# A change to a kernel

A Trainium2 kernel in raw Bass. Each change is traced through the code before it is run; then its result is given, and at the end why.

## The inputs

From the reference program:

~~~python
D_MODEL = 1024
BATCH = 1
SEQ = 512
DEPTH = 1
HEAD_DIM = 64
FOX_HEADS = 8
SB_HEADS = 4
POOL_GROUPS = 4
POOL_WINDOWS = (2, 4, 8, 16)
POOL_GROUP_DIM = 64
FOX_W = FOX_HEADS * HEAD_DIM
SB_W = SB_HEADS * HEAD_DIM
POOL_W = POOL_GROUPS * POOL_GROUP_DIM
D_MIX = FOX_W + POOL_W + SB_W
Q_BLOCK = 128
EPS = 1e-6
NEG = -1e30
IN_SPLITS = (
    FOX_W, FOX_W, FOX_W, FOX_W,
    FOX_HEADS,
    POOL_W, POOL_W,
    SB_W, SB_W, SB_W, SB_W,
)
D_IN = sum(IN_SPLITS)
DEPTH_2 = 2
N_A_LAYERS = DEPTH_2 // 2
N_B_LAYERS = DEPTH_2 - N_A_LAYERS
M_HEADS = 4
M_DV = D_MODEL // M_HEADS
M_DK = M_DV // 2
M_CHUNK = 64
GATE_CAP = 15.0
M_QK_W = M_HEADS * M_DK
M_V_W = M_HEADS * M_DV
M_IN_COLS = 2 * M_QK_W + 2 * M_V_W + 2 * M_HEADS
M_SPLITS = [M_QK_W, 2 * M_QK_W, 2 * M_QK_W + M_V_W, 2 * M_QK_W + 2 * M_V_W, 2 * M_QK_W + 2 * M_V_W + M_HEADS]
A_HEAD_DIM = 64
A_Q_HEADS = D_MODEL // A_HEAD_DIM
A_KV_HEADS = 4
A_GROUP = A_Q_HEADS // A_KV_HEADS
WINDOW = 128
PLE_DIM = 256
def setup_inputs(seed=0):
    out = dict(first_inputs(seed))
    for name, value in second_inputs(seed + 1).items():
        if name != "x":
            out[name + "_2"] = value
    return out
def setup_inputs(seed=0):
    import zlib
    import numpy as np
    out = dict(_drawn_inputs(seed))
    spreads = {}
    factors = {'norm_g': 4.388,
     'q_norm_g': 31.036,
     'k_norm_g': 26.308,
     'pool_scale': 22.882,
     'a_b_igate_2': 200.0,
     'a_head_norm_g_2': 200.0,
     'kv_b_2': 8.0,
     'b_b_q_2': 47.857,
     'b_sinks_2': 8.0,
     'b_b_o_2': 4.247,
     'ple_b_gate_2': 8.0,
     'a_b_fgate_2': 8.0}
    for name, (base, spread) in spreads.items():
        noise = np.random.default_rng([zlib.crc32(name.encode()), seed]).standard_normal(out[name].shape)
        drawn = base * np.exp(spread * noise) if base else spread * noise
        out[name] = __import__('jax').numpy.asarray(drawn.astype(out[name].dtype))
    for name, factor in factors.items():
        out[name] = (out[name] * factor).astype(out[name].dtype)
    return out
~~~

## The kernel

This version passes the check below. Parts that the changes do not touch are left out, as marked.

~~~python
from contextlib import ExitStack
import numpy as np
import concourse.bass as bass
from concourse import mybir
F32 = mybir.dt.float32
F32R = mybir.dt.float32r
I32 = mybir.dt.int32
BF16 = mybir.dt.bfloat16
ACT = mybir.ActivationFunctionType
ALU = mybir.AluOpType
P = 128
T = 512
NT = T // P
D = 1024
KD = D // P
D_FF = 4 * D
HALF_FF = D_FF // 2 // P
HD = 64
FOX_HEADS, SB_HEADS, POOL_GROUPS = 8, 4, 4
M_HEADS, M_DK, M_DV = 4, 128, 256
Q_HEADS = 16
POOL_WINDOWS = (2, 4, 8, 16)
PAD = POOL_WINDOWS[-1]
ROPE_DIM, ROPE_THETA = 16, 500000.0
# ... lines 25 to 31 left out
ACC = 4
PACKED_AT = {0: 0, 1: T, 3: T + 3 * P, 2: 2 * T}
# ... lines 34 to 44 left out
    def __init__(self, first, tiles, per_tile, act_before, dve_before, reader):
        self.first, self.tiles, self.per_tile, self.reader = first, tiles, per_tile, reader
        self.blocks = int(tiles * per_tile)
        self.last = first + self.blocks
        self.act_before, self.dve_before = act_before, dve_before
        self.before = act_before if reader == "act" else dve_before
# ... lines 51 to 62 left out
    half = ROPE_DIM // 2
# ... lines 64 to 90 left out
    at, cols = {}, []
    for name, a in parts.items():
        a = np.asarray(a, np.float32)
        at[name] = (sum(x.shape[1] for x in cols), a.shape[1])
        cols.append(a)
    return at, np.ascontiguousarray(np.concatenate(cols, 1))
CONST_AT, CONSTANTS = constant_columns()
# ... lines 98 to 102 left out
PARAM_AT = {}
for _name, _width in PARAM_WIDTHS:
    PARAM_AT[_name] = (sum(w for _, w in PARAM_AT.values()), _width)
N_PARAMS = sum(w for _, w in PARAM_WIDTHS)
Q_ORDER = [(2 * g + half) * 4 + j for g in range(2) for j in range(4) for half in range(2)]
# ... lines 108 to 121 left out
def early(i, n):
    return isinstance(i, int) and i < n
def build(nc, x, weights, constants, params, positions, ple_in, out):
    with ExitStack() as ctx:
        def sb(name, shape, dt=F32, where=ctx):
            return where.enter_context(nc.sbuf_tensor(name, shape, dt))
        def sem(name):
            return ctx.enter_context(nc.semaphore(name))
        X = sb("X", [P, KD, T])
# ... lines 131 to 135 left out
        CONST = sb("CONST", [P, CONSTANTS.shape[1]])
        PARAM = sb("PARAM", [P, N_PARAMS])
        SUM, SQSUM = sb("SUM", [P, T]), sb("SQSUM", [P, T])
        SQ = sb("SQ", [P, 2, T])
        MEAN, RSTD = sb("MEAN", [P, T]), sb("RSTD", [P, T])
# ... lines 141 to 152 stand in the diff
            PX = sb("PX", [P, 2, PAD + T], F32, part)
            V1 = sb("V1", [P, NT, 6, P], F32, part)
            with ExitStack() as sub:
                POS_I = sb("POS_I", [1, T], I32, sub)
                POS_F = sb("POS_F", [1, T], F32, sub)
                ANG, TURN = sb("ANG", [P, T], F32, sub), sb("TURN", [P, T], F32, sub)
# ... lines 159 to 172 stand in the diff
                ATT = sb("ATT", [P, 2, PACKED], F32, sub)
                SP_T = sb("SP_T", [P, 2, PACKED], F32, sub)
        with ExitStack() as part:
            MQK = sb("MQK", [P, 8, T], F32, part)
# ... lines 177 to 179 left out
            DEC = sb("DEC", [P, M_HEADS, PACKED], F32, part)
            STATS = sb("STATS", [P, M_HEADS, NT, 6], F32, part)
            AGGR = sb("AGGR", [P, M_HEADS, NT, 2], F32, part)
            with ExitStack() as sub:
                MG = sb("MG", [36, 3, T], F32, sub)
                ROWS = sb("ROWS", [M_HEADS, 4, T], F32, sub)
        with ExitStack() as part:
# ... lines 187 to 193 stand in the diff
            H_hi = sb("H_hi", [P, HALF_FF, T], F32R, part)
            H_lo = sb("H_lo", [P, HALF_FF, T], F32R, part)
            RELU = sb("RELU", [P, 2, T], F32, part)
            with ExitStack() as sub:
                SQR = sb("SQR", [P, 2, T], F32, sub)
# ... lines 199 to 202 left out
        PS = ctx.enter_context(nc.psum_tensor("PS", [P, 8, T], F32))
        def const(name, width=None, row=slice(None), skip=0):
            at, full = CONST_AT[name]
            return CONST[row, at + skip:at + skip + (width or full)]
        def param(name, i=0, rows=slice(None)):
            at = PARAM_AT[name][0]
# ... lines 209 to 224 left out
        centred, normed, x_ready = sem("centred"), sem("normed"), sem("x_ready")
        act_own, dve_own = sem("act_own"), sem("dve_own")
# ... lines 227 to 233 stand in the diff
        proj_part = sem("proj_part")
        pos_float, pos_wide = sem("pos_float"), sem("pos_wide")
        angle_ready, angle_done = sem("angle_ready"), sem("angle_done")
        qk_sq, qk_ms, qk_sd, qk_normed = sem("qk_sq"), sem("qk_ms"), sem("qk_sd"), sem("qk_normed")
        fox_soft, fox_rows, fox_gates_in = sem("fox_soft"), sem("fox_rows"), sem("fox_gates_in")
        pooled, pool_done = sem("pooled"), sem("pool_done")
        sb_scored, sb_soft, sb_sp1, sb_sp, sb_summed, sb_att, sb_weighed = (
            sem("sb_" + n) for n in ("scored", "soft", "sp1", "sp", "summed", "att", "weighed"))
        m_tanh, m_capped, m_soft, m_log_f, m_shifted, m_rows, m_cols_turned, m_cols = (
            sem("m_" + n) for n in ("tanh", "capped", "soft", "log_f", "shifted", "rows", "cols_turned", "cols"))
        m_spread, m_dec, m_scored, m_w, m_weighed, m_den_read, m_var, m_sd, m_normed, m_turned = (
            sem("m_" + n) for n in ("spread", "dec", "scored", "w", "weighed", "den_read", "var", "sd", "normed", "turned"))
# ... lines 246 to 253 stand in the diff
                self.sink_in = sem(name + "_sink_in")
# ... lines 255 to 274 stand in the diff
            return flat[:, 0:PACKED] if j is None else flat[:, PACKED_AT[j] + skip:PACKED_AT[j] + T - j * P]
        def packed(buffer, slot, j=None, skip=0, width=None):
            if j is None:
                return buffer[:, slot, :]
            at = PACKED_AT[j] + skip
# ... lines 280 to 284 left out
        TURNED_BANK = [0, 1, 2, 4, 5, 3, 6, 7]
        def mixed1(k):
            return QK[:, k, :] if not isinstance(k, int) or k < 4 else G1[:, k, :]
        H2F = MQK[:].rearrange("p a t -> p (a t)").rearrange("p (h i c) -> p h i c", h=M_HEADS, i=NT)
        class Own:
            def __init__(self, eng, s):
                self.eng, self.s, self.n = eng, s, 0
                self.loop, self.start, self.per = None, 0, 0
# ... lines 293 to 295 left out
            def wait(self):
                n = self.n
                if self.loop is not None:
                    n = self.start + (self.n - self.start) + self.loop * self.per
                self.eng.wait_ge(self.s, n)
            def enter(self, loop, per):
                self.loop, self.start, self.per = loop, self.n, per
            def leave(self, rounds):
                assert self.n - self.start == self.per, (self.n - self.start, self.per)
                self.n = self.start + rounds * self.per
                self.loop = None
        A_STAGE = {n: i for i, n in enumerate(["norm", "mixed1", "x1", "mixed2", "ln0", "ln1", "ple0", "mixed3",
                                               "ln2", "ln3"])}
# ... lines 309 to 348 left out
        def _(pe):
# ... lines 350 to 401 left out
            def turn_values(phase, at):
                ph = PLAN[phase]
                def turn(i):
# ... lines 405 to 407 left out
                    for t in range(NT):
                        mm = pe.transpose(PS[:, beside_bank(i), t * P:t * P + P], SQ[:, i % 2, t * P:t * P + P],
# ... lines 410 to 415 left out
            def norm_columns(source, at):
                for t in range(NT):
                    mm = pe.matmul(PS[:, 5, at + t:at + t + 1], source[:, t * P:t * P + P], const("mean", 1), start=True,
# ... lines 419 to 428 left out
            def head_norm(i):
# ... lines 430 to 432 left out
                if i >= 2:
# ... lines 434 to 503 stand in the diff
                    at = PARAM_AT["w_pool"][0] + c * P
                    pe.matmul(PS[:, 6 + c, :], PARAM[:, at:at + P], POOLED[:, c, :], start=True,
                              stop=True).then_inc(pool_done, 1)
            def stick_scores(h):
                if h == 1:
                    pe.wait_ge(mix_ready, KD + FOX_HEADS // 2)
                elif h >= 2:
                    pe.wait_ge(sb_att, h - 1)
                for j in range(NT):
                    mm = pe.matmul(packed_scores(h, j), SBK[:, h // 2, j * P:j * P + P], SBQ[:, h, j * P:T],
                                   start=j != 3, stop=True, skip_group_check=True)
                mm.then_inc(sb_scored, 1)
            def stick_breaking():
                def sums(h, tiles=range(NT)):
                    pe.wait_ge(sb_sp, NT * (h + 1))
                    for j in tiles:
# ... lines 520 to 524 left out
                        mm = pe.matmul(packed_scores(h, j)[:, 0:P], IDENT_B[:], BEFORE_B[:], start=False, stop=True,
# ... lines 526 to 528 left out
                def gate(i):
                    ph = PLAN["late1"]
                    slot = (ph.first + i) % W_SLOTS
                    pe.wait_ge(w_lo, ph.first + i + 1)
                    if i:
                        pe.wait_ge(by_act, ph.before + i)
                    for k in range(KD):
                        w = slice(k * P, k * P + P)
                        pe.matmul(PS[:, 7, :], W_hi[:, slot, w], A_hi[:, k, :], start=k == 0, stop=False)
                        pe.matmul(PS[:, 7, :], W_lo[:, slot, w], A_hi[:, k, :], start=False, stop=False)
                        done = pe.matmul(PS[:, 7, :], W_hi[:, slot, w], A_lo[:, k, :], start=False, stop=k == KD - 1)
                    done.then_inc(block_done, 1)
                def weigh(h):
                    c, half = h // 2, slice(h % 2 * HD, h % 2 * HD + HD)
                    pe.wait_ge(sb_att, h + 1)
                    for j in range(NT):
# ... lines 545 to 551 stand in the diff
                weigh(0)
                stick_scores(2)
                sums(1, range(1, NT))
                gate(0)
# ... lines 556 to 564 left out
            def memory_columns():
                pe.wait_ge(v_ready, 14)
                pe.wait_ge(m_rows, 1)
                for t in range(NT):
                    for r in range(2):
                        mm = pe.transpose(PS[:, 6, (t * 2 + r) * M_HEADS:(t * 2 + r + 1) * M_HEADS],
# ... lines 571 to 586 left out
                def scores(h):
                    if h:
                        pe.wait_ge(m_w, h)
                    for j in range(NT):
                        mm = pe.matmul(packed_scores(1, j), MQK[:, 2 * h + 1, j * P:j * P + P], MQK[:, 2 * h, j * P:T],
                                       start=j != 3, stop=True, skip_group_check=True)
                    mm.then_inc(m_scored, 1)
# ... lines 594 to 634 left out
            def project(l, i):
# ... lines 636 to 643 left out
                for k in range(2):
# ... lines 645 to 648 left out
                    mm = pe.matmul(PS[:, i % ACC, :], W_hi[:, slot, w], P_lo[:, k, :], start=False, stop=k == 1)
# ... lines 650 to 669 left out
            from_a("sbpool1", "norm")
# ... lines 671 to 687 stand in the diff
            from_a("qk2", "x1")
# ... lines 689 to 695 left out
            pe.wait_ge(mix_ready, 2 * KD + WOVEN)
# ... lines 697 to 702 left out
            def turn_behind_rope(i):
                pe.wait_ge(roped, 10)
# ... lines 705 to 720 stand in the diff
            embed(1)
        @block.scalar
        def _(act):
            own = Own(act, act_own)
            held, tables = [0], [8]
            def sums(phase, step):
                ph = PLAN[phase]
                def tile(i, j):
                    act.wait_ge(block_done, (i + 1) * int(ph.per_tile) + ph.first)
# ... lines 730 to 734 left out
            def hold():
                at = held[0] = held[0] % 8 + 1
                act.activation(HOLD_ACT[:, at:at + 1], HOLD_ACT[:, 0:1], ACT.Copy)
            def load_table(func):
                at = tables[0] = tables[0] + 1
# ... lines 740 to 789 left out
            def values(at_v, bias=False):
                def step(i, bank, at):
                    if i >= 2:
                        act.wait_ge(turned, at_v + i - 1)
                    if bias:
                        act.activation(SQ[:, i % 2, :], bank, ACT.Identity, bias=param("b_v", i)).then_inc(by_act, 1)
                    else:
                        act.activation(SQ[:, i % 2, :], bank, ACT.Copy).then_inc(by_act, 1)
                return step
            def into(dst, func, bias=None):
                def step(i, bank, at):
# ... lines 801 to 851 stand in the diff
                    own(act.activation(z, z, ACT.Exp, scale=-1.0))
                    own.wait()
                    act.activation(z, z, ACT.Ln, bias=1.0).then_inc(sb_soft, 1)
# ... lines 855 to 960 left out
            def embed(l):
# ... lines 962 to 971 left out
                for i in range(KD):
                    if l == 0:
                        split(X[:, i, :], i, "ple0", embedded, i + 1)
                    else:
                        act.wait_ge(embedded, KD + i + 1)
                        act.dma_start(out[i], X[:, i, :]).then_inc(out_done, 16)
            def rope(i, bank, at):
                if i >= 2:
                    act.wait_ge(roped, i - 1)
                act.activation(RAWQ[:, i % 2, :], bank, ACT.Identity, bias=param("b_rope", i)).then_inc(by_act, 1)
            first_norm()
            sums("qk1", fox_qk)
# ... lines 984 to 1008 stand in the diff
                split(X[:, k, :], k, 2, by_dve, PLAN["out1"].before + k + 1)
            sums("gates2", memory_gates)
            sums("qk2", into(lambda i: MQK[:, 2 * i if i < M_HEADS else 2 * (i - M_HEADS) + 1, :], ACT.Copy))
            sums("v2", values(6))
# ... lines 1013 to 1018 left out
            mlp(0)
# ... lines 1020 to 1037 stand in the diff
            embed(1)
            act.wait_ge(out_done, 16 * KD)
        @block.vector
        def _(dve):
            own = Own(dve, dve_own)
            def low_part(k, stage_at, source):
                dve.wait_ge(a_hi, k + (stage_at + 1))
                dve.tensor_tensor(A_lo[:, k, :], source, A_hi[:, k, :].bitcast(F32), ALU.subtract).then_inc(a_lo, 1)
            def prepare():
                dve.memset(MEAN[:], 1.0)
# ... lines 1048 to 1053 stand in the diff
                dve.wait_ge(zeroed, 1)
            def angles():
# ... lines 1056 to 1092 left out
                    dve.tensor_scalar(RSTD[:, t * P:t * P + P], const("ident"), SMALL[:, 48 + t:49 + t], None,
                                      ALU.mult).then_inc(diag_ready, 1)
# ... lines 1095 to 1127 left out
            def fox_qk():
                for i in range(8):
                    dve.wait_ge(qk_sd, i + 1)
                    own(dve.reciprocal(MIX[:, i % 2, :], MIX[:, i % 2, :]))
                    own.wait()
                    g = GK[:, 0:1] if i < 4 else param("k_norm_g")
                    dve.scalar_tensor_tensor(out=QK[:, i, :], in0=QK[:, i, :], scalar=g, in1=MIX[:, i % 2, :],
                                             op0=ALU.mult, op1=ALU.mult).then_inc(qk_normed, 1)
            def store_values(at_v, n, dst):
# ... lines 1137 to 1195 stand in the diff
                own(dve.memset(WIN[:, :, 0:PAD], 0.0))
                for c in range(2):
                    src, dst = PX[:, c, :], 0
                    steps = POOL_WINDOWS[2 * c + 1].bit_length() - 1
                    for s in range(steps):
                        rows = slice(HD, P) if s == steps - 1 else slice(0, P)
                        own.wait()
# ... lines 1203 to 1233 left out
                def mix(c):
                    dve.wait_ge(sb_weighed, 2 * c + 2)
                    dve.wait_ge(late_gates, 1)
                    dve.tensor_tensor(mixed1(6 + c), PS[:, 6 + c, :], G1[:, 6 + c, :], ALU.mult).then_inc(mix_ready, 1)
# ... lines 1238 to 1386 left out
                def mix(f):
                    dve.wait_ge(m_turned, f + 1)
                    mix_slot(f, 24)
                    dve.scalar_tensor_tensor(out=MIX[:, f % 2, :], in0=PS[:, TURNED_BANK[f], :], scalar=param("head_g", f),
                                             in1=O2[:, f, :], op0=ALU.mult, op1=ALU.mult).then_inc(mix_ready, 1)
# ... lines 1392 to 1407 left out
            def rope():
                ph = PLAN["rope3"]
                for i in range(10):
# ... lines 1411 to 1419 left out
                    dve.tensor_tensor(QK3[:, i, :], QK3[:, i, :], ROT[:], ALU.add).then_inc(roped, 1)
# ... lines 1421 to 1425 left out
            dve.tensor_copy(IDENT_B[:], const("ident"))
            dve.tensor_copy(FOX_MASK_B[:], const("fox_mask"))
# ... lines 1428 to 1434 stand in the diff
            pool()
# ... lines 1436 to 1452 stand in the diff
                low_part(k, KD * A_STAGE["x1"], X[:, k, :])
# ... lines 1454 to 1457 left out
            layer_norm(0, KD * A_STAGE["ln0"])
            mlp(0)
# ... lines 1460 to 1477 stand in the diff
            layer_norm(3, KD * A_STAGE["ln3"])
            embed(1)
def _blocks(w):
    k, m = w.shape
# ... lines 1482 to 1501 left out
        half = D_FF // 2
# ... lines 1503 to 1512 left out
    def col(v, at=0):
# ... lines 1514 to 1522 left out
    sinks = np.broadcast_to(a["b_sinks_2"][0][np.array(Q_ORDER)][None, :], (P, Q_HEADS))
# ... lines 1524 to 1559 left out
~~~

## The check

Each version is built for the chip and then run in the instruction-level simulator with its race detector on. The run must end, and the outputs must be finite and agree with the reference within bounds. A version can fail by a data race, a semaphore race, a deadlock, NaN or inf, wrong values, a read of memory that it has not written, or a refusal by the build. The simulator fills memory that was never written with NaN and refuses most reads of bytes that still belong to an earlier tile.

## Change 1, to the kernel above

~~~diff
--- before.py
+++ after.py
@@ -141,12 +141,13 @@
         COS, SIN = sb("COS", [P, T]), sb("SIN", [P, T])
         MIX = sb("MIX", [P, 2, T])
         SMALL = sb("SMALL", [P, 64])
+        NEG_SINK = sb("NEG_SINK", [P, Q_HEADS])
         GK = sb("GK", [P, 1])
         EPS_COL = sb("EPS_COL", [P, 2])
         HOLD, HOLD_ACT = sb("HOLD", [1, 1 + W_SLOTS]), sb("HOLD_ACT", [1, 20])
         IDENT_B, FOX_MASK_B = sb("IDENT_B", [P, P], BF16), sb("FOX_MASK_B", [P, P], BF16)
         BEFORE_B, PAST_B = sb("BEFORE_B", [P, P], BF16), sb("PAST_B", [P, P], BF16)
-        BAND_MASK_B, ONE_B = sb("BAND_MASK_B", [P, 2 * P], BF16), sb("ONE_B", [3, P], BF16)
+        BAND_MASK_B, ONE_B = sb("BAND_MASK_B", [P, 2 * P], BF16), sb("ONE_B", [P, P], BF16)
         with ExitStack() as part:
             QK = sb("QK", [P, 8, T], F32, part)
             SBQ, SBK = sb("SBQ", [P, SB_HEADS, T], F32, part), sb("SBK", [P, 2, T], F32, part)
@@ -159,14 +160,13 @@
                 ROT_TMP = sb("ROT_TMP", [P, T], F32, sub)
             G1 = sb("G1", [P, 8, T], F32, part)
             with ExitStack() as sub:
-                NEG_C = sb("NEG_C", [3, FOX_HEADS, T], BF16, sub)
+                NEG_C = sb("NEG_C", [P, FOX_HEADS, T], BF16, sub)
                 with ExitStack() as prelude:
                     FF = sb("FF", [FOX_HEADS, 3, T], F32, prelude)
                     FF_PART = sb("FF_PART", [FOX_HEADS, 3, T], BF16, prelude)
                 with ExitStack() as prelude:
                     WIN = sb("WIN", [P, 2, PAD + T], F32, prelude)
                     POOLED = sb("POOLED", [P, 2, T], F32, prelude)
-                STAGE_Q = sb("STAGE_Q", [P, 2, T], F32, sub)
                 PR, PT = sb("PR", [P, 2, T], F32, sub), sb("PT", [P, 2, T], F32, sub)
                 O_T = sb("O_T", [P, NT, P], F32, sub)
             with ExitStack() as sub:
@@ -187,7 +187,6 @@
             QK3 = sb("QK3", [P, 10, T], F32, part)
             V3 = sb("V3", [P, NT, 2, P], F32, part)
             RAWQ, ROT = sb("RAWQ", [P, 2, T], F32, part), sb("ROT", [P, T], F32, part)
-            STAGE_Q3 = sb("STAGE_Q3", [P, 2, T], F32, part)
             PR3, PT3 = sb("PR3", [P, 2, T], F32, part), sb("PT3", [P, 2, T], F32, part)
             O_T3 = sb("O_T3", [P, NT, P], F32, part)
         with ExitStack() as part:
@@ -227,7 +226,7 @@
         turned = sem("turned")
         v_ready = sem("v_ready")
         zeroed, hold_set = sem("zeroed"), sem("hold_set")
-        stage_zeroed = sem("stage_zeroed")
+        rows_zeroed = sem("rows_zeroed")
         mix_ready = sem("mix_ready")
         gated = sem("gated")
         embedded = sem("embedded")
@@ -246,8 +245,8 @@
         late_gates = sem("late_gates")
         rope_swapped, roped = sem("rope_swapped"), sem("roped")
         class Attention:
-            def __init__(self, name):
-                self.staged = sem(name + "_staged")
+            def __init__(self, name, pairs, paired, keys):
+                self.pairs, self.paired, self.keys = pairs, paired, keys
                 self.scored = sem(name + "_scored")
                 self.scores_read = sem(name + "_scores_read")
                 self.maxed = sem(name + "_maxed")
@@ -255,20 +254,34 @@
                 self.sinked = sem(name + "_sinked")
                 self.exped = sem(name + "_exped")
                 self.turned = sem(name + "_turned")
-                self.turned_read = sem(name + "_turned_read")
+                self.read_by_act = sem(name + "_read_by_act")
+                self.read_by_dve = sem(name + "_read_by_dve")
                 self.weighed = sem(name + "_weighed")
                 self.o_read = sem(name + "_o_read")
                 self.pair_turned = sem(name + "_pair_turned")
-        FOX, SWA = Attention("fox"), Attention("swa")
+                self.steps = NT * pairs
+                self.per_step = 1 if paired else 2
+                self.per_pair = NT * self.per_step
+            def groups(self, v):
+                return [(v, (0, 1))] if self.paired else [(2 * v, (0,)), (2 * v + 1, (1,))]
+            def width(self, v):
+                return self.keys(v % NT)[1]
+            def at(self, v, h):
+                return h * self.width(v) if self.paired else 0
         def fox_keys(i):
             return 0, (i + 1) * P
         def swa_keys(i):
             return (0, P) if i == 0 else ((i - 1) * P, 2 * P)
-        def sink_at(p, h):
-            at = PARAM_AT["sinks"][0]
-            if isinstance(p, int):
-                return slice(at + 2 * p + h, at + 2 * p + h + 1)
-            return bass.ds(p * 2 + (at + h), 1)
+        FOX, SWA = Attention("fox", 4, False, fox_keys), Attention("swa", 8, True, swa_keys)
+        def score_bank(v, h):
+            return 2 + 2 * (v % 2) + h
+        def sum_columns(p):
+            return SMALL[:, 16 + 8 * (p % 2):24 + 8 * (p % 2)]
+        def sink_pair(p, neg=False):
+            if neg:
+                return NEG_SINK[:, 2 * p:2 * p + 2]
+            at = PARAM_AT["sinks"][0] + 2 * p
+            return PARAM[:, at:at + 2]
         def packed_scores(h, j=None, skip=0):
             banks = PS[:, 3:6, :] if h % 2 == 0 else PS[:, 0:3, :]
             flat = banks.rearrange("p b t -> p (b t)")
@@ -434,70 +447,72 @@
                     pe.wait_ge(qk_sd, i - 1)
                 pe.matmul(PS[:, beside_bank(i), :], const("head_mean"), SQ[:, i % 2, :], start=True,
                           stop=True).then_inc(qk_ms, 1)
-            def softmax_attention(S, keys, stage, values, mask, log_gates=None):
-                PR_, PT_, O_, Q_ = stage
+            def softmax_attention(S, stage, queries, keys_of, values, mask, mixed_before, log_gates=None, last=None):
+                PR_, PT_, O_ = stage
                 def turn_outputs(p):
-                    pe.wait_ge(S.o_read, p * 2 + 2)
+                    pe.wait_ge(S.o_read, p + 1)
                     for t in range(NT):
-                        mm = pe.transpose(PS[:, 2, t * P:t * P + P], O_[:, t, :], const("ident"))
+                        mm = pe.transpose(PS[:, p % 2, t * P:t * P + P], O_[:, t, :], const("ident"))
                     mm.then_inc(S.pair_turned, 1)
-                def pair(p, k_tile, next_k=None, first=False, last=None):
-                    def u(n):
-                        return p * 8 + n
-                    def scores(pair_, n, k_tile):
-                        h, i = n // NT, n % NT
-                        first, width = keys(i)
-                        bank = 3 + n % 3
-                        if i == 0:
-                            pe.wait_ge(S.staged, pair_ * 2 + (h + 1))
-                        if n >= 3:
-                            pe.wait_ge(S.exped, u(n) - 2)
-                        pe.matmul(PS[:, bank, 0:width], Q_[:, h, i * P:i * P + P], k_tile[:, first:first + width],
-                                  start=True, stop=False)
+                def scores(v):
+                    p, i = v // NT, v % NT
+                    first, width = S.keys(i)
+                    if v >= 2:
+                        pe.wait_ge(S.exped, 2 * (v - 1))
+                    for h in range(2):
+                        half = slice(h * HD, h * HD + HD)
+                        pe.matmul(PS[:, score_bank(v, h), 0:width], queries(p)[half, i * P:i * P + P],
+                                  keys_of(p)[half, first:first + width], start=True, stop=False)
+                    mw = min(mask.shape[1], width)
+                    for h in range(2):
+                        bank = score_bank(v, h)
                         if log_gates is not None:
-                            pe.matmul(PS[:, bank, 0:width], ONE_B[:], log_gates(pair_, h)[:, 0:width], start=False,
-                                      stop=False)
-                        mw = mask.shape[1] if width >= mask.shape[1] else width
+                            pe.matmul(PS[:, bank, 0:width], ONE_B[:], log_gates(p, h)[:, 0:width], start=False, stop=False)
                         mm = pe.matmul(PS[:, bank, width - mw:width], IDENT_B[:], mask[:, mask.shape[1] - mw:], start=False,
                                        stop=True)
-                        mm.then_inc(S.scored, 1)
-                    def transposes(n):
-                        first, width = keys(n % NT)
-                        pe.wait_ge(S.exped, u(n) + 1)
-                        if not early(u(n), 2):
-                            pe.wait_ge(S.turned_read, u(n) - 1)
+                    mm.then_inc(S.scored, 1)
+                def read(n):
+                    by = S.read_by_dve if n % 2 else S.read_by_act
+                    pe.wait_ge(by, n // 2 + 1)
+                def transposes(v, n, heads):
+                    pe.wait_ge(S.exped, 2 * v + heads[-1] + 1)
+                    if n >= 2:
+                        read(n - 2)
+                    for h in heads:
+                        for j in range(S.width(v) // P):
+                            at = S.at(v, h) + j * P
+                            mm = pe.transpose(PS[:, 6 + n % 2, at:at + P], PR_[:, n % 2, at:at + P], const("ident"))
+                    mm.then_inc(S.turned, 1)
+                def weigh(v, n, heads):
+                    p, i = v // NT, v % NT
+                    keys_from, width = S.keys(i)
+                    read(n)
+                    if n % S.per_pair == 0 and p >= 2:
+                        pe.wait_ge(mix_ready, mixed_before + p - 1)
+                    for h in heads:
+                        half = slice(h * HD, h * HD + HD)
                         for j in range(width // P):
-                            mm = pe.transpose(PS[:, 6 + n % 2, j * P:j * P + P], PR_[:, n % 2, j * P:j * P + P],
-                                              const("ident"))
-                        mm.then_inc(S.turned, 1)
-                    def weigh(n):
-                        h, i = n // NT, n % NT
-                        keys_from, width = keys(i)
-                        pe.wait_ge(S.turned_read, u(n) + 1)
-                        if i == 0 and not first:
-                            pe.wait_ge(S.o_read, p * 2 + (h - 1))
-                        for j in range(width // P):
-                            mm = pe.matmul(PS[:, h, i * P:i * P + P], PT_[:, n % 2, j * P:j * P + P],
-                                           values(p, keys_from // P + j), start=j == 0, stop=(j + 1) * P == width)
-                        mm.then_inc(S.weighed, 1)
-                    if first:
-                        scores(p, 0, k_tile)
-                        scores(p, 1, k_tile)
-                    for n in range(8):
-                        if n + 2 < 8:
-                            scores(p, n + 2, k_tile)
-                        transposes(n)
-                        if n:
-                            weigh(n - 1)
-                        if n == 3 and not first:
-                            turn_outputs(p - 1)
-                        if n + 2 >= 8 and next_k is not None:
-                            scores(p + 1, n - 6, next_k)
-                    if last:
-                        last()
-                    weigh(7)
-                pair.turn_outputs = turn_outputs
-                return pair
+                            at = S.at(v, h) + j * P
+                            mm = pe.matmul(PS[:, p % 2, i * P + h * HD:i * P + h * HD + HD], PT_[:, n % 2, at:at + P],
+                                           values(p, keys_from // P + j)[:, half], start=j == 0, stop=(j + 1) * P == width)
+                    mm.then_inc(S.weighed, 1)
+                before = None
+                scores(0)
+                scores(1)
+                for v in range(S.steps):
+                    for n, heads in S.groups(v):
+                        transposes(v, n, heads)
+                        if before:
+                            weigh(*before)
+                        before = v, n, heads
+                    if v + 2 < S.steps:
+                        scores(v + 2)
+                    if v % NT == 2 and v > NT:
+                        turn_outputs(v // NT - 1)
+                if last:
+                    last()
+                weigh(*before)
+                turn_outputs(S.pairs - 1)
             def pool_product():
                 for c in range(2):
                     pe.wait_ge(pooled, c + 1)
@@ -545,7 +560,6 @@
                         mm = pe.matmul(PS[half, 6 + c, j * P:T], V1[:, j, 4 + c, half], packed(ATT, h % 2, j),
                                        start=j == 0, stop=j == NT - 1, skip_group_check=True)
                     mm.then_inc(sb_weighed, 1)
-                pair.turn_outputs(3)
                 stick_scores(1)
                 sums(0)
                 sums(1, range(0, 1))
@@ -671,17 +685,13 @@
             from_a("v1", "norm", turn_values("v1", 0))
             pool_product()
             from_a("silu1", "norm")
-            pair = softmax_attention(FOX, fox_keys, (PR, PT, O_T, STAGE_Q),
-                                     lambda p, j: V1[:, j, p, :], FOX_MASK_B,
-                                     lambda p, h: NEG_C[:, p * 2 + h, :])
             pe.wait_ge(fox_gates_in, 48)
             pe.wait_ge(v_ready, 6)
+            pe.wait_ge(qk_normed, 8)
             pe.wait_ge(by_act, PLAN["late1"].before)
-            k = lambda p: QK[:, p + 4, :]
-            pair(0, k(0), k(1), first=True)
-            with pe.Fori(1, 3) as p:
-                pair(p, k(p), k(p + 1))
-            pair(3, k(3), last=lambda: stick_scores(0))
+            softmax_attention(FOX, (PR, PT, O_T), lambda p: QK[:, p, :], lambda p: QK[:, p + 4, :],
+                              lambda p, j: V1[:, j, p, :], FOX_MASK_B, KD, lambda p, h: NEG_C[:, p * 2 + h, :],
+                              last=lambda: stick_scores(0))
             stick_breaking()
             from_a("out1", "mixed1")
             from_a("gates2", "x1")
@@ -705,16 +715,8 @@
                 turn_v3(i)
             from_a("v3", "ple0", turn_behind_rope)
             pe.wait_ge(v_ready, 16)
-            for g in range(2):
-                pair = softmax_attention(SWA, swa_keys, (PR3, PT3, O_T3, STAGE_Q3),
-                                         lambda p, j: V3[:, j, g, :], BAND_MASK_B)
-                k = QK3[:, g, :]
-                if g == 0:
-                    pair(0, k, k, first=True)
-                with pe.Fori(4 * g + (g == 0), 4 * g + 3) as p:
-                    pair(p, k, k)
-                pair(4 * g + 3, k, QK3[:, 1, :] if g == 0 else None)
-            pair.turn_outputs(7)
+            softmax_attention(SWA, (PR3, PT3, O_T3), lambda p: QK3[:, p + 2, :], lambda p: QK3[:, p // 4, :],
+                              lambda p, j: V3[:, j, p // 4, :], BAND_MASK_B, 3 * KD)
             from_a("out3", "mixed3")
             layer_stats(2)
             mlp(1)
@@ -801,51 +803,47 @@
                     b = {} if bias is None else {"bias": param(bias, i)}
                     act.activation(dst(i), bank, func, **b).then_inc(by_act, 1)
                 return step
-            def softmax_attention(S, keys, stage, mixed_at=None, sinks=False):
-                PR_, PT_, Q_ = stage
-                def place(p, h, query, first=False):
-                    if not first:
-                        act.wait_ge(S.scored, p * 8 + (4 * h - 4))
-                        hold()
-                    half = slice(h * HD, h * HD + HD)
-                    act.activation(Q_[half, h, :], query[half], ACT.Copy).then_inc(S.staged, 1)
+            def softmax_attention(S, stage, mixed_at=None):
+                PR_, PT_ = stage
                 def mixed(p):
                     act.wait_ge(mix_ready, p + (mixed_at + 1))
-                    hold()
                     act.activation(A_hi[:, p, :], MIX[:, 0, :], ACT.Copy).then_inc(a_hi, 1)
-                def pair(p, queries, first=False, last=False):
-                    def u(n):
-                        return p * 8 + n
-                    def copy(n):
-                        _, width = keys(n % NT)
-                        act.wait_ge(S.turned, u(n) + 1)
-                        if not early(u(n), 2):
-                            act.wait_ge(S.weighed, u(n) - 1)
-                        act.activation(PT_[:, n % 2, 0:width], PS[:, 6 + n % 2, 0:width], ACT.Copy).then_inc(S.turned_read, 1)
-                    def sink(h):
-                        act.wait_ge(S.sink_in, p * 2 + (h + 1))
-                        e = SMALL[:, 8 + 4 * h:12 + 4 * h]
-                        act.activation(e, e, ACT.Exp).then_inc(S.sinked, 1)
-                    for n in range(8):
-                        _, width = keys(n % NT)
-                        act.wait_ge(S.maxed, u(n) + 1)
-                        act.activation(PR_[:, n % 2, 0:width], PS[:, 3 + n % 3, 0:width], ACT.Exp, bias=SMALL[:, n:n + 1],
-                                       accum_out=SMALL[:, 16 + n:17 + n]).then_inc(S.exped, 1)
-                        if n:
-                            copy(n - 1)
-                        if n == 4 and sinks:
-                            sink(0)
-                        if n == 5 and not first and mixed_at is not None:
+                def exponent(v, n, h):
+                    p, i, width, at = v // NT, v % NT, S.width(v), S.at(v, h)
+                    act.wait_ge(S.maxed, v + 1)
+                    if n >= 2:
+                        act.wait_ge(S.turned, n - 1)
+                    act.activation(PR_[:, n % 2, at:at + width], PS[:, score_bank(v, h), 0:width], ACT.Exp,
+                                   bias=SMALL[:, 2 * i + h:2 * i + h + 1],
+                                   accum_out=sum_columns(p)[:, 2 * i + h:2 * i + h + 1]).then_inc(S.exped, 1)
+                def copy(v, n, heads):
+                    width = len(heads) * S.width(v)
+                    act.wait_ge(S.turned, n + 1)
+                    if n >= 2:
+                        act.wait_ge(S.weighed, n - 1)
+                    act.activation(PT_[:, n % 2, 0:width], PS[:, 6 + n % 2, 0:width], ACT.Copy).then_inc(S.read_by_act, 1)
+                before = None
+                for v in range(S.steps):
+                    p, i = v // NT, v % NT
+                    for n, heads in S.groups(v):
+                        for h in heads:
+                            exponent(v, n, h)
+                            if before and before[1] % 2 == 0:
+                                copy(*before)
+                            before = None
+                        before = v, n, heads
+                    if mixed_at is not None:
+                        if i == 0 and p:
+                            act.wait_ge(S.sink_in, p)
+                            act.activation(SMALL[:, 8:16], SMALL[:, 8:16], ACT.Exp).then_inc(S.sinked, 1)
+                        if i == 3 and p:
                             mixed(p - 1)
-                        if n == 1 and not first:
-                            place(p, 1, queries(p))
-                        if n == 3 and not last:
-                            place(p + 1, 0, queries(p + 1))
-                    copy(7)
-                    if sinks:
-                        sink(1)
-                pair.place, pair.mixed = place, mixed
-                return pair
+                if before[1] % 2 == 0:
+                    copy(*before)
+                if mixed_at is not None:
+                    act.wait_ge(S.sink_in, S.pairs)
+                    act.activation(SMALL[:, 8:16], SMALL[:, 8:16], ACT.Exp).then_inc(S.sinked, 1)
+                    mixed(S.pairs - 1)
             def stick_breaking():
                 def softplus(h):
                     z = packed(ATT, h % 2)
@@ -984,25 +982,17 @@
             head_sd(7)
             sums("gates1", fox_gates)
             act.wait_ge(fox_rows, 3)
+            act.wait_ge(rows_zeroed, 1)
             for part in range(3):
                 act.dma_start(NEG_C[part:part + 1, :, :], FF_PART[:, part, :]).then_inc(fox_gates_in, 16)
             sums("sbpool1", sb_pool)
             sums("v1", values(0))
             angles()
             sums("silu1", into(lambda i: G1[:, i, :], ACT.Silu))
-            pair = softmax_attention(FOX, fox_keys, (PR, PT, STAGE_Q))
-            act.wait_ge(qk_normed, 8)
             act.wait_ge(fox_gates_in, 48)
             act.wait_ge(pool_done, 2)
-            act.wait_ge(stage_zeroed, 1)
-            queries = lambda p: QK[:, p, :]
-            for h in range(2):
-                pair.place(0, h, queries(0), first=True)
             load_table(ACT.Exp)
-            pair(0, queries, first=True)
-            with act.Fori(1, 3) as p:
-                pair(p, queries)
-            pair(3, queries, last=True)
+            softmax_attention(FOX, (PR, PT))
             stick_breaking()
             act.wait_ge(block_done, PLAN["out1"].last)
             for k in range(KD):
@@ -1020,18 +1010,9 @@
             embed(0)
             sums("rope3", rope)
             act.wait_ge(roped, 10)
-            pair = softmax_attention(SWA, swa_keys, (PR3, PT3, STAGE_Q3), 24, True)
-            act.wait_ge(stage_zeroed, 2)
-            queries = lambda p: QK3[:, p + 2, :]
-            for h in range(2):
-                pair.place(0, h, queries(0), first=True)
             load_table(ACT.Exp)
             sums("v3", values(14, True))
-            pair(0, queries, first=True)
-            with act.Fori(1, 7) as p:
-                pair(p, queries)
-            pair(7, queries, last=True)
-            pair.mixed(7)
+            softmax_attention(SWA, (PR3, PT3), 3 * KD)
             squares("out3", 2)
             layer_norm(2, "mix_g1", "mix_b1", "ln2")
             mlp(1)
@@ -1048,6 +1029,7 @@
                 dve.memset(SQSUM[:], 0.0)
                 dve.memset(PX[:, :, 0:PAD], 0.0)
                 dve.memset(SBQ[:], 0.0)
+                dve.memset(NEG_C[:], 0.0).then_inc(rows_zeroed, 1)
                 dve.memset(HOLD_ACT[:], 0.0)
                 dve.memset(EPS_COL[:, 1:2], LN_EPS)
                 dve.memset(EPS_COL[:, 0:1], EPS).then_inc(zeroed, 1)
@@ -1137,59 +1119,74 @@
                 for i in range(n):
                     dve.wait_ge(turned, at_v + i + 1)
                     dve.tensor_copy(dst(i), PS[:, 4 + i % 2, :].rearrange("p (t f) -> p t f", t=NT)).then_inc(v_ready, 1)
-            def softmax_attention(S, keys, O_, a_at, sinks, gate):
-                def outputs(p, h):
-                    total, e = SMALL[:, 16 + 4 * h:20 + 4 * h], SMALL[:, 8 + 4 * h:12 + 4 * h]
-                    dve.wait_ge(S.weighed, p * 8 + (4 * h + 4))
-                    if sinks:
-                        dve.wait_ge(S.sinked, p * 2 + (h + 1))
-                        own(dve.tensor_tensor(total, total, e, ALU.add))
+            def softmax_attention(S, PT_, O_, a_at=None, gate=None):
+                def maxima(v):
+                    p, i, width = v // NT, v % NT, S.width(v)
+                    raw, neg = SMALL[:, 32 + 2 * (v % 2):34 + 2 * (v % 2)], SMALL[:, 2 * i:2 * i + 2]
+                    bank = score_bank(v, 0)
+                    dve.wait_ge(S.scored, v + 1)
+                    dve.tensor_reduce(raw, PS[:, bank:bank + 2, 0:width], mybir.AxisListType.X,
+                                      ALU.max).then_inc(S.scores_read, 1)
+                    dve.wait_ge(S.scores_read, v + 1)
+                    if gate:
+                        dve.tensor_scalar(neg, raw, -1.0, None, ALU.mult).then_inc(S.maxed, 1)
+                    else:
+                        dve.scalar_tensor_tensor(out=neg, in0=raw, scalar=-1.0, in1=sink_pair(p, True), op0=ALU.mult,
+                                                 op1=ALU.min).then_inc(S.maxed, 1)
+                def copy(v, n, heads):
+                    width = len(heads) * S.width(v)
+                    dve.wait_ge(S.turned, n + 1)
+                    if n >= 2:
+                        dve.wait_ge(S.weighed, n - 1)
+                    dve.tensor_copy(PT_[:, n % 2, 0:width], PS[:, 6 + n % 2, 0:width]).then_inc(S.read_by_dve, 1)
+                def sinks(p):
+                    dve.wait_ge(S.maxed, NT * (p + 1))
+                    dve.tensor_tensor(SMALL[:, 8:16].rearrange("p (i h) -> p i h", h=2),
+                                      SMALL[:, 0:8].rearrange("p (i h) -> p i h", h=2),
+                                      sink_pair(p).unsqueeze(1).broadcast_to([P, NT, 2]), ALU.add).then_inc(S.sink_in, 1)
+                def outputs(p):
+                    total = sum_columns(p)
+                    dve.wait_ge(S.weighed, S.per_pair * (p + 1))
+                    if not gate:
+                        dve.wait_ge(S.sinked, p + 1)
+                        own(dve.tensor_tensor(total, total, SMALL[:, 8:16], ALU.add))
                         own.wait()
                     own(dve.reciprocal(total, total))
                     own.wait()
-                    half = slice(h * HD, h * HD + HD)
-                    dve.tensor_tensor(O_[:, :, half], PS[:, h, :].rearrange("p (i c) -> p i c", i=NT)[:, :, half],
-                                      total.unsqueeze(2).broadcast_to([P, NT, HD]), ALU.mult).then_inc(S.o_read, 1)
-                def pair(p, first_pair=False):
-                    def u(n):
-                        return p * 8 + n
-                    for n in range(8):
-                        _, width = keys(n % NT)
-                        h = n // NT
-                        raw, neg_max = SMALL[:, 32 + n % 2:33 + n % 2], SMALL[:, n:n + 1]
-                        dve.wait_ge(S.scored, u(n) + 1)
-                        dve.tensor_reduce(raw, PS[:, 3 + n % 3, 0:width], mybir.AxisListType.X,
-                                          ALU.max).then_inc(S.scores_read, 1)
-                        dve.wait_ge(S.scores_read, u(n) + 1)
-                        if sinks:
-                            dve.tensor_scalar(neg_max, raw, sinks(p, h), -1.0, ALU.max, ALU.mult).then_inc(S.maxed, 1)
-                        else:
-                            dve.tensor_scalar(neg_max, raw, -1.0, None, ALU.mult).then_inc(S.maxed, 1)
-                        if sinks and n % NT == NT - 1:
-                            dve.wait_ge(S.maxed, u(n) + 1)
-                            dve.tensor_scalar(SMALL[:, 8 + 4 * h:12 + 4 * h], SMALL[:, 4 * h:4 * h + 4], sinks(p, h), None,
-                                              ALU.add).then_inc(S.sink_in, 1)
-                        if n == 2 and not first_pair:
-                            outputs(p - 1, 1)
-                        if n == 4 and not first_pair:
-                            mix(p - 1)
-                        if n == 5:
-                            outputs(p, 0)
-                        if n == 7 and not first_pair and not gate:
-                            low_part(p - 1, a_at, MIX[:, 0, :])
+                    dve.tensor_tensor(O_[:].rearrange("p t (h c) -> p (t h) c", h=2),
+                                      PS[:, p % 2, :].rearrange("p (n c) -> p n c", c=HD),
+                                      total.unsqueeze(2).broadcast_to([P, 2 * NT, HD]), ALU.mult).then_inc(S.o_read, 1)
                 def mix(p):
                     if not gate:
                         dve.wait_ge(a_lo, p + a_at)
                     dve.wait_ge(S.pair_turned, p + 1)
                     if gate:
-                        dve.tensor_tensor(mixed1(p), PS[:, 2, :], gate(p), ALU.mult).then_inc(mix_ready, 1)
+                        dve.tensor_tensor(mixed1(p), PS[:, p % 2, :], gate(p), ALU.mult).then_inc(mix_ready, 1)
                     else:
-                        dve.tensor_copy(MIX[:, 0, :], PS[:, 2, :]).then_inc(mix_ready, 1)
-                def mixed(p):
-                    mix(p)
-                    low_part(p, a_at, MIX[:, 0, :])
-                pair.outputs, pair.mix, pair.mixed = outputs, mix, mixed
-                return pair
+                        dve.tensor_copy(MIX[:, 0, :], PS[:, p % 2, :]).then_inc(mix_ready, 1)
+                before = None
+                for v in range(S.steps):
+                    p, i = v // NT, v % NT
+                    maxima(v)
+                    if i == NT - 1 and not gate:
+                        sinks(p)
+                    if before:
+                        copy(*before)
+                    before = next(((v, n, heads) for n, heads in S.groups(v) if n % 2), None)
+                    if i == 1 and p:
+                        outputs(p - 1)
+                    if i == 3 and p:
+                        mix(p - 1)
+                    if i == 0 and p >= 2 and not gate:
+                        low_part(p - 2, a_at, MIX[:, 0, :])
+                if before:
+                    copy(*before)
+                if not gate:
+                    low_part(S.pairs - 2, a_at, MIX[:, 0, :])
+                outputs(S.pairs - 1)
+                mix(S.pairs - 1)
+                if not gate:
+                    low_part(S.pairs - 1, a_at, MIX[:, 0, :])
             def pool():
                 dve.wait_ge(fox_gates_in, 48)
                 dve.wait_ge(by_act, PLAN["v1"].act_before)
@@ -1428,7 +1425,8 @@
             dve.tensor_copy(BEFORE_B[:], const("before_add"))
             dve.tensor_copy(PAST_B[:], const("past_add"))
             dve.tensor_copy(BAND_MASK_B[:], const("band_mask"))
-            dve.tensor_copy(ONE_B[:], const("one", P, slice(0, 3)))
+            dve.tensor_copy(ONE_B[:], const("one"))
+            dve.tensor_scalar(NEG_SINK[:], PARAM[:, PARAM_AT["sinks"][0]:PARAM_AT["sinks"][0] + Q_HEADS], -1.0, None, ALU.mult)
             fox_qk()
             fox_gates()
             angles()
@@ -1436,17 +1434,8 @@
             store_values(0, 6, lambda i: V1[:, :, i, :])
             pool_outputs()
             own.wait()
-            dve.memset(STAGE_Q[:], 0.0).then_inc(stage_zeroed, 1)
-            pair = softmax_attention(FOX, fox_keys, O_T, 8, None, lambda p: G1[:, p, :])
             dve.wait_ge(by_act, PLAN["late1"].before)
-            pair(0, True)
-            with dve.Fori(1, 4) as p:
-                own.enter(p - 1, 2)
-                pair(p)
-                own.leave(3)
-            pair.outputs(3, 1)
-            own.wait()
-            pair.mix(3)
+            softmax_attention(FOX, PT, O_T, gate=lambda p: G1[:, p, :])
             stick_breaking()
             residual("out1")
             for k in range(KD):
@@ -1460,18 +1449,9 @@
             layer_norm(1, KD * A_STAGE["ln1"])
             embed(0)
             dve.wait_ge(angle_done, 2)
-            dve.memset(STAGE_Q3[:], 0.0).then_inc(stage_zeroed, 1)
             rope()
             store_values(14, 2, lambda i: V3[:, :, i, :])
-            pair = softmax_attention(SWA, swa_keys, O_T3, KD * A_STAGE["mixed3"], lambda p, h: PARAM[:, sink_at(p, h)],
-                                     None)
-            pair(0, True)
-            with dve.Fori(1, 8) as p:
-                own.enter(p - 1, 4)
-                pair(p)
-                own.leave(7)
-            pair.outputs(7, 1)
-            pair.mixed(7)
+            softmax_attention(SWA, PT3, O_T3, KD * A_STAGE["mixed3"])
             residual("out3", 2, ALPHA, "b_o")
             layer_norm(2, KD * A_STAGE["ln2"])
             mlp(1)
~~~

### Trace

1. Diff, in order.
- Buffers: NEG_SINK [P,16] added; ONE_B and NEG_C grow from 3 to 128 partitions; STAGE_Q and STAGE_Q3 go.
- Semaphores: `rows_zeroed` replaces `stage_zeroed`; `turned_read` splits into `read_by_act` and `read_by_dve`; `staged` goes.
- Banks: scores use 2 to 5, transposed probabilities 6 and 7, outputs and turned pairs p % 2.
- PE: scores contract 64 rows per head; loops are unrolled; `turn_outputs(3)` moves out of `stick_breaking`.
- ACT: exponent per head, even copies, sinks, `mixed`.
- DVE: both heads' maxima in one reduce, odd copies, sinks, outputs, mix; memset of NEG_C; NEG_SINK.

2. Space and overlays. NEG_C takes 8 KiB per partition either way, and ONE_B 256 bytes. NEG_SINK adds 64 bytes while the stages free 4 KiB each. Does the early NEG_C memset hit POS_I, POS_F, ANG, TURN or ROT_TMP? Those take 10 KiB from where G1 begins; G1 is 16 KiB and NEG_C follows it. No overlap.

3. NEG_C contents. The memset increments `rows_zeroed`; ACT waits for 1 before its three DMAs, and PE waits `fox_gates_in` 48. Rows 3 to 127 are zero, so the K=128 product with ONE_B adds only the three parts, provided ONE_B is finite. `const("one")` now uses the constant's full width; its definition is left out. The old call needed P positionally to reach `row`, so it shows no other width. NEG_SINK reads PARAM; the load's wait is in left-out lines.

4. Score matmuls. `queries(p)[half]` and `keys_of(p)[half]` both start at partition 0 or 64, legal row tiles. Heads go to banks 2+2*(v%2) and the next, so the two row tiles never share a bank. The following K=128 matmuls overlap both row groups and accumulate in program order. The old Q_ held zeros in the other half, so the product is unchanged.

5. Entry to FOX. PE waits `fox_gates_in` 48, `v_ready` 6, `qk_normed` 8 and `by_act` late1.before. The removed `staged` wait carried no other operand that PE now reads. Banks 6 and 7 hold pool products read by DVE: the first transpose needs `exped` 1, hence `maxed` 1, which DVE issues after `pool_outputs()` and `own.wait()`. PR and PT lie over WIN and POOLED; ACT waits `pool_done` 2 before PR, and PT is written only after `turned`.

6. FOX first trips. PE: scores 0 and 1, T0 (exped 1), T1 (exped 2), weigh 0 (ACT copy 0, issued after the exponent of n=1), scores 2 (exped 2). DVE: maxima 0, maxima 1, copy 1 (turned 2), maxima 2. At v=1: T2 needs read 0, weigh 1 needs DVE copy 1, T3 needs read 1, weigh 2 needs ACT copy 2, scores 3 needs exped 4. DVE reaches copy 3 after maxima 2, whose scores precede T2. No cycle.

7. FOX middle. DVE v=5 runs outputs(0) on weighed 8; weigh 7 is in PE v=4, fed by copy 7 in DVE v=4. PE v=6 turns pair 0 after o_read 1; DVE v=7 mixes it. Weigh 16, which reuses bank 0, waits mix_ready 8+2-1=9. Does mix(0) bring 9? The old `stick_scores(1)` waits KD+4 to get bank 2 back from mix(3), a wait that must be both reachable and sufficient, so four fox mixes end at 12.

8. SMALL. Negated maxima use 0:8, sinks 8:16, sums 16:32 by p%2, raw 32:36. Could maxima(v+4) overwrite a bias still in use? It waits for scores(v+4), gated on exped 2*(v+3), which covers step v. Sums of p are rewritten by exponents of p+2, behind maxima issued after outputs(p). Closed.

9. Slots. Exponent n waits turned n-1 (T of n-2 has read PR). Copies wait weighed n-1. T of n waits read n-2. Counts n//2+1 match for odd and even n.

10. Leaving FOX. `last` issues stick_scores(0) into banks 3 to 5 after T31, which waited exped 32, so all score reads are over. Gate(0) writes bank 7 after weigh(31) waited DVE copy 31. Bank 1 is read by mix(3); stick_scores(1) in banks 0 to 2 waits KD+4. mixed1(p) overwrites QK[:, p] only after pair_turned, when the pair's scores are done.

11. ATT and SP_T overlay. PACKED is 1280, so ATT covers bytes 0 to 10240 and SP_T 10240 to 20480. NEG_C is 0 to 8192, PR to 12288, PT to 16384, O_T to 18432. Could SP_T be written while weigh(31) reads PT or turn_outputs(3) reads O_T? DVE reaches stick_breaking after mix(3), which waited pair_turned 4. ACT's printed writes touch ATT, over NEG_C and PR slot 0, whose last reads precede T31's end. The SP_T writer is left out, so this rests on the printed lines only.

12. SWA. n equals v; two heads of width up to 256 fill 512 columns of PR and of one bank. neg = min(-raw, -sink) and 8:16 receives sink+neg: equal to the old maximum. Pair p: sinks(p) at i=3, ACT Exp at i=0 of p+1, outputs at i=1 on sinked p+1, and the next write of 8:16 two steps later. No reuse hazard.

13. SWA waits. DVE v=4p+3 mixes p-1 on pair_turned p; PE turns it at 4p+2 after o_read p, given at DVE 4p+1. ACT's mixed(p-1) at 4p+3 comes after its exponent and copy 4p+2, so nothing upstream is starved. mix(p-1) needs a_lo 56+p-1, from low_part(p-2) at 4p, whose a_hi came at ACT 4p-1. Tail: copy 31, low_part 6, outputs 7 (weighed 32, sinked 8), mix 7, low_part 7; ACT gives sinked 8, then mixed(7). Complete.

14. Layout. `"p t (h c) -> p (t h) c"` matches PS columns i*128+h*64 and sums 2i+h. The reduce over `PS[:, bank:bank+2, 0:width]` yields [P,2]; scalar_tensor_tensor gets SBUF operands of that shape. `outputs` has one PSUM tensor input, within the limit the Trainium skill's PSUM page gives VectorE.

15. After SWA. Bank 1 is read by mix(7), where it was bank 2 before. If out3 block 0 is in bank 0 and needs every a_lo, block 1 comes after mix(7); bank 0's mix(6) precedes outputs(7), whose o_read 8 PE waited for. `from_a`'s body is left out.

16. Weighing. No printed line shows a fault. The riskiest new access is weigh's reuse of output bank p%2, closed by `pe.wait_ge(mix_ready, mixed_before + p - 1)`; next come the SP_T overlay and the width of `one`. The forecast is a pass.

Verdict before the run: it passes the check (chance of passing: 78 in 100).

### Result

The version passed the check. It also gave the right result on a Trainium2 chip.

## Why change 1 passed

A near version deadlocked:

~~~text
DeadlockException: Deadlock detected!
simulate(): machine quiescent with 11 timeline(s) still parked — deadlock:
  Core 0: ACT waits for DVE, DVE waits for ACT.
  The program has branches, so an instruction said to be still to come may never run.
  Core 0: ACT is stuck at I-8165 (Activation, kernel.py:810): mix_ready (Sem143) is 25 and must be >= 57. DVE I-10034 (TensorCopy, kernel.py:1166) would add 1, but comes 15 instructions after I-10007, where DVE is stuck; 6 more instructions would add to it.
[cut]
~~~

From that version to this one:

~~~diff
--- before.py
+++ after.py
@@ -717,5 +717,5 @@
             pe.wait_ge(v_ready, 16)
             softmax_attention(SWA, (PR3, PT3, O_T3), lambda p: QK3[:, p + 2, :], lambda p: QK3[:, p // 4, :],
-                              lambda p, j: V3[:, j, p // 4, :], BAND_MASK_B, KD * A_STAGE["mixed3"])
+                              lambda p, j: V3[:, j, p // 4, :], BAND_MASK_B, 3 * KD)
             from_a("out3", "mixed3")
             layer_stats(2)
@@ -1013,5 +1013,5 @@
             load_table(ACT.Exp)
             sums("v3", values(14, True))
-            softmax_attention(SWA, (PR3, PT3), KD * A_STAGE["mixed3"])
+            softmax_attention(SWA, (PR3, PT3), 3 * KD)
             squares("out3", 2)
             layer_norm(2, "mix_g1", "mix_b1", "ln2")
~~~

`mix_ready` counts only the first norm and the mixes, while `A_STAGE` counts stages of A. The code fixes the rule: a wait must use the base its own semaphore has reached. That base is 24 before this attention; the removed ACT call passed the literal `24`, and this version passes `3 * KD`.

ACT's `act.wait_ge(mix_ready, p + (mixed_at + 1))` therefore asks for 25 at p = 0, which `mix(0)` supplies at DVE step 7. PE's `mixed_before + p - 1` asks for 25 at p = 2.

The near version passed `KD * A_STAGE["mixed3"]`, which is 8 × 7 = 56, to both engines. ACT then waited for 57 with the count at 25. The next mix comes only at DVE step 11. DVE is likely parked before it in `low_part(0)` at step 8, which waits for the `a_hi` that ACT's stuck `mixed(0)` would give; the message says only that DVE waits for ACT. Its "6 more instructions" fit mixes 2 to 7.

DVE's own `a_at` stays `KD * A_STAGE["mixed3"]`, because it indexes `a_hi` and `a_lo`, which do count stages. In this version each mix supplies the count that the next waits need, and the run completed on the chip too.

The trace in hindsight. The forecast was right. Step 13 decided it by following the SWA mix, `low_part` and tail, but it recounted only the `a_lo` base, 56+p-1. It left ACT's `mix_ready` wait, 25+p, and PE's, 23+p, uncomputed, and those are the waits whose base the near version had wrong; ACT's is where it deadlocked. Step 16 named PE's line as the closing one, yet its base was worked only for FOX in step 7 (9 at p = 2).

Steps 3, 11 and 15 rested on left-out lines: the width of `one`, the load behind NEG_SINK, the SP_T writer and `from_a`. The passing run shows none of these broke the check.

To carry over. When one call's base number is rewritten for several engines, check each wait against the count its own semaphore has reached: here `mix_ready` starts at 24 where `a_hi` and `a_lo` start at 56.
